# A change to a kernel

A Trainium2 kernel in raw Bass. Each change is traced through the code before it is run; then its result is given, and at the end why.

## The inputs

From the reference program:

~~~python
D_MODEL = 1024
BATCH = 1
SEQ = 512
DEPTH = 1
DEC_BATCH = 1
DEC_SEQ = 64
PAST_LEN = 128
CHUNK = 64
H_M = 4
HD_M = 128
D_M = H_M * HD_M
CONV_W = 4
H_FOX = 8
HD_FOX = 64
D_FOX = H_FOX * HD_FOX
FOX_BLOCK = 128
H_MEM = 4
HD_MEM = 128
D_MEM = H_MEM * HD_MEM
N_MEM = 256
N_BRANCH = 3
SPLIT_SIZES = (D_M, D_M, D_M, D_M, H_M, H_M, D_FOX, D_FOX, D_FOX, H_FOX, D_MEM, N_BRANCH * D_MODEL)
N_IN = 4 * D_M + 2 * H_M + 3 * D_FOX + H_FOX + D_MEM + N_BRANCH * D_MODEL
PEER_HEADS = 8
PEER_DQ = 256
N_KEYS = 128
N_EXPERTS = N_KEYS * N_KEYS
PEER_TOPK = 16
PEER_BLOCK = 256
EPS = 1e-6
kernel_name = 'hybrid_mlstm_fox_peer_stream'
~~~

The reference program's inputs, by name, type and shape:

~~~text
x_prompt: float32 [1, 512, 1024]
x_sample: float32 [1, 64, 1024]
mem_prompt: float32 [1, 256, 1024]
cache_fox_k: float32 [1, 1, 128, 8, 64]
cache_fox_v: float32 [1, 1, 128, 8, 64]
cache_fox_lf: float32 [1, 1, 128, 8]
state_mlstm_c: float32 [1, 1, 4, 128, 128]
state_mlstm_n: float32 [1, 1, 4, 128]
state_mlstm_m: float32 [1, 1, 4]
state_conv: float32 [1, 1, 3, 1024]
cache_mem_k: float32 [1, 1, 256, 4, 128]
cache_mem_v: float32 [1, 1, 256, 4, 128]
norm_mix: float32 [1, 1024]
w_in: float32 [1, 1024, 7184]
conv_w: float32 [1, 4, 1024]
conv_b: float32 [1, 1024]
b_m_i: float32 [1, 4]
b_m_f: float32 [1, 4]
norm_m_head: float32 [1, 512]
b_fox_f: float32 [1, 8]
norm_mem: float32 [1, 1024]
w_mem_kv: float32 [1, 1024, 1024]
w_up_m: float32 [1, 512, 1024]
w_up_f: float32 [1, 512, 1024]
w_up_c: float32 [1, 512, 1024]
w_out: float32 [1, 1024, 1024]
norm_ffn: float32 [1, 1024]
peer_wq: float32 [1, 1024, 2048]
peer_keys: float32 [1, 8, 2, 128, 128]
peer_u: float32 [1, 16384, 1024]
peer_v: float32 [1, 16384, 1024]
norm_final: float32 [1024]
~~~

## The kernel

This version passes the check below. Parts that the changes do not touch are left out, as marked.

~~~python
from contextlib import ExitStack
import concourse.bass as bass
from concourse import mybir
F32 = mybir.dt.float32
BF16 = mybir.dt.bfloat16
U32 = mybir.dt.uint32
ALU = mybir.AluOpType
ACT = mybir.ActivationFunctionType
AX = mybir.AxisListType
P = 128
D = 1024
KT = D // P
TP, TS = 512, 64
T = TP + TS
HALF = T // 2
NTT = 5
NMEM = 256
PAST = 128
HM, HF, HC = 4, 8, 4
FD = 64
NB = 3
EPS = 1e-6
NPH = 8
NKEY = 128
TOPK = 16
NHC = NPH * 2
NCH = 128
# ... lines 28 to 48 stand in the diff
NBLK = T // TBLK
GT = 4
BODY = RING
# ... lines 52 to 56 left out
N_MD, N_MA = 13, 13
def attention_items():
    items = [("fox", 2 * hp + hh, qi) for hp in range(HF // 2) for qi in range(NTT) for hh in range(2)]
    return items + [("mem", h, qi) for h in range(HC) for qi in range(NTT)]
def out_slot(kind, h):
    return h // 2 if kind == "fox" else 4 + h
def columns(kind, qi):
    if kind == "mem":
        return NMEM
    return (qi + 1) * P if qi < 4 else PAST + TS
def scale_of(kind):
    return FD ** -0.5 if kind == "fox" else 128 ** -0.5
# ... lines 69 to 74 stand in the diff
        BASE = (nc.sbuf_base + 63) // 64 * 64
        used = [BASE]
        def place(name, offset, shape, dt):
            return nc.alloc_sbuf_tensor_at(name, shape, dt, offset=offset)
# ... lines 79 to 86 left out
        def sem(name):
            return ctx.enter_context(nc.semaphore(name))
        ps = ctx.enter_context(nc.psum_tensor("ps", [P, 8, 512], F32))
        xT = sb("xT", [P, KT, T], F32)
        act_hi = sb("act_hi", [P, KT, T], BF16)
        act_lo = sb("act_lo", [P, KT, T], BF16)
        raw = sb("raw", [P, RAW, 1024], F32)
        w_hi = sb("w_hi", [P, RING, 1024], BF16)
        w_lo = sb("w_lo", [P, RING, 1024], BF16)
        par = sb("par", [P, N_PAR], F32)
        ones = sb("ones", [P, P], F32)
        ident = sb("ident", [P, P], F32)
# ... lines 99 to 102 left out
        epsb = sb("epsb", [P, 1], F32)
        oneb = sb("oneb", [P, 1], F32)
        ARENA = used[0]
        proj = place("proj", ARENA, [P, 24, T], F32)
        proj_b = place("proj_b", ARENA, [P, 24, 2, T], BF16)
# ... lines 108 to 114 left out
        mv = sb("mv", [P, NTT, 512], F32)
        fv = sb("fv", [P, NTT, 512], F32)
        qz = place("qz", V0, [P, 2, 2, T], F32)
        mg_hi = place("mg_hi", V0, [P, KT, T], BF16)
        mg_lo = place("mg_lo", V0 + KT * T * 2, [P, KT, T], BF16)
# ... lines 120 to 125 left out
        kpast = sb("kpast", [P, HF // 2, PAST], F32)
        vpast = sb("vpast", [P, 512], F32)
        W0 = used[0]
        wk = sb("wk", [P, 5, T], F32)
        R0 = used[0]
        lsig = sb("lsig", [40, T], F32)
        m_row = sb("m_row", [4, T], F32)
        nM = sb("nM", [4, T], F32)
# ... lines 134 to 139 stand in the diff
        sm = sb("sm", [P, 2, TS], F32)
        ws = sb("ws", [P, 8], F32)
        c0 = sb("c0", [P, HM, P], F32)
        n0 = sb("n0", [P, HM], F32)
        m0b = sb("m0b", [P, HM], F32)
        m0 = sb("m0", [4, 1], F32)
        xs = place("xs", W0 + 2 * T * 4, [P, KT, 3 + TS], F32)
        assert used[0] <= nc.sbuf_usable_end, used[0] - nc.sbuf_usable_end
        S = place("S", ARENA, [P, NTT, NHC, NKEY], F32)
# ... lines 149 to 180 left out
        Hb = sb("Hb", [P, 2, GRP, T], F32)
        wb = sb("wb", [P, 2, T], F32)
        fin_sq = sb("fin_sq", [P, KT, T], F32)
# ... lines 184 to 189 stand in the diff
        keys_in = sem("keys_in")
        consts, filled = sem("consts"), sem("filled")
        n_sq, n_ssq, n_rms, n_inv = sem("n_sq"), sem("n_ssq"), sem("n_rms"), sem("n_inv")
        n_scaled, n_hi, n_lo = sem("n_scaled"), sem("n_hi"), sem("n_lo")
        t_evac, nat_evac = sem("t_evac"), sem("nat_evac")
        row_dve, row_act, c_turned, cS_ready = sem("row_dve"), sem("row_act"), sem("c_turned"), sem("cS_ready")
        xs_ready, conv_step, conv_y, conv_done = sem("xs_ready"), sem("conv_step"), sem("conv_y"), sem("conv_done")
        early_out, late_out, conv_out = sem("early_out"), sem("late_out"), sem("conv_out")
        m_bc, m_s, m_arg, m_exp, m_mask = sem("m_bc"), sem("m_s"), sem("m_arg"), sem("m_exp"), sem("m_mask")
        m_sw, m_acc, m_act, m_dve, m_ssq = sem("m_sw"), sem("m_acc"), sem("m_act"), sem("m_dve"), sem("m_ssq")
        m_kt, m_st = sem("m_kt"), sem("m_st")
        q_apart, cum_zero = sem("q_apart"), sem("cum_zero")
# ... lines 202 to 209 stand in the diff
        b_col, b_hot, b_prod, b_evac, b_written = (
            sem("b_col"), sem("b_hot"), sem("b_prod"), sem("b_evac"), [sem("b_written0"), sem("b_written1")])
        h_written = [sem("h_written0"), sem("h_written1")]
        gh_in = [sem("gh_in0"), sem("gh_in1")]
        gelu_done, w_mul, w_hi_done, w_lo_done = sem("gelu_done"), sem("w_mul"), sem("w_hi_done"), sem("w_lo_done")
        v_ready, acc_done = sem("v_ready"), sem("acc_done")
        y_out = sem("y_out")
        items = attention_items()
# ... lines 218 to 297 left out
        def _(act):
# ... lines 299 to 324 left out
            def high_half(n, k, load_count=None):
                act.wait_ge(raw_loaded[k % RAW], load_count)
                act.activation(w_hi[:, k % RING, :], raw[:, k % RAW, :], ACT.Copy).then_inc(hi_ready, 1)
            def high_unit(n):
                if n >= RING:
                    act.wait_ge(unit_used, n - RING + 1)
                high_half(n, n, 16 * (n // RAW + 1))
# ... lines 332 to 342 left out
            root(1, wk[:, 1, :].rearrange("p (a b) -> p a b", a=2), ps[:, 0:2, 0:HALF])
            for n in range(RAW, RING):
                high_unit(n)
            high(1, mix_h, act_hi)
# ... lines 347 to 383 stand in the diff
            act.dma_start(o["m_p"], m_row[:, TP - 1:TP]).then_inc(late_out, 16)
# ... lines 385 to 390 stand in the diff
                    rows = P if j < 4 else TS
                    act.wait_ge(m_arg, q + 1)
                    buf = wk[0:rows, j % 2, 0:n]
                    act.activation(buf, buf, ACT.Exp).then_inc(m_exp, 1)
                    if j == 0:
                        act.wait_ge(m_bc, h + 1)
                        act.activation(sm[:, 0, :], ps[:, 3, 0:TS], ACT.Exp, bias=m0b[:, h:h + 1]).then_inc(m_act, 1)
                        act.activation(wk[:, 2, 0:TP], ps[:, 4, :], ACT.Exp, scale=-1.0).then_inc(m_act, 1)
                        act.activation(wk[:, 2, TP:T], ps[:, 3, TS:2 * TS], ACT.Exp, scale=-1.0).then_inc(m_act, 1)
                        act.wait_ge(m_dve, N_MD * h + 1)
# ... lines 401 to 422 stand in the diff
                act.wait_ge(a_tr, i + 1)
                if i >= 2:
                    act.wait_ge(a_pv, i - 1)
                dst = wk[:, 2 + i % 2, 0:512]
                if qi < 4:
                    act.activation(dst[:, 0:nb * P], ps[:, 2 + i % 2, 0:nb * P], ACT.Copy).then_inc(a_pt, 1)
                elif kind == "mem":
                    act.activation(dst.rearrange("p (b t) -> p b t", b=4)[:, 0:2, 0:TS],
                                   ps[:, 2 + i % 2, :].rearrange("p (b t) -> p b t", b=4)[:, 0:2, 0:TS],
                                   ACT.Copy).then_inc(a_pt, 1)
                else:
                    act.activation(dst[:, 0:TS], ps[:, 2 + i % 2, 0:TS], ACT.Copy)
                    act.activation(dst[0:TS, P:P + TS], ps[0:TS, 2 + i % 2, P:P + TS], ACT.Copy).then_inc(a_pt, 1)
            def out_high(i):
                kind, h, qi = items[i]
# ... lines 438 to 446 stand in the diff
                act.wait_ge(a_neg, i + 1)
                if i >= 2:
                    act.wait_ge(a_tr, i - 1)
                act.activation(wk[0:n, i % 2, 0:cols], ps[0:n, i % 2, 0:cols], ACT.Exp,
                               bias=st[0:n, i % 2, 0:1], scale=scale_of(kind),
# ... lines 452 to 491 stand in the diff
            act.dma_start(keys[:, :, :], a["keysT"]).then_inc(keys_in, 16)
            root(2, wk[:, 1, :].rearrange("p (a b) -> p a b", a=2), ps[:, 4:6, 0:HALF])
            high(2, proj[:, 8:8 + KT, :], act_hi)
            for q in range(NHC):
                n = U_WQ + q
                act.wait_ge(unit_used, n + 1)
# ... lines 498 to 573 left out
        def _(dve):
            def norm(i, x, col, rs, h, hi, lo):
# ... lines 576 to 578 left out
                for k in range(KT + 1):
                    if k < KT:
                        dve.scalar_tensor_tensor(out=h[:, k, :], in0=x[:, k, :], scalar=par[:, col + k:col + k + 1],
                                                 in1=rs, op0=ALU.mult, op1=ALU.mult).then_inc(n_scaled, 1)
                    if k and hi is not None:
                        dve.wait_ge(n_hi, KT * i + k)
                        dve.tensor_tensor(lo[:, k - 1, :], h[:, k - 1, :], hi[:, k - 1, :], ALU.subtract).then_inc(n_lo, 1)
            dve.wait_ge(par_in, 16)
            norm(0, mem_x, C_MEM, wk[:, 0, 0:NMEM], mem_h, mem_hi, mem_lo)
            norm(1, xT, C_MIX, wk[:, 1, :], mix_h, act_hi, act_lo)
# ... lines 589 to 599 stand in the diff
            dve.wait_ge(xs_ready, 1)
            step = 0
            for c in range(KT):
                y = wk[:, 3 + c % 2, :]
                w = [par[:, C_CW + 8 * j + c:C_CW + 8 * j + c + 1] for j in range(4)]
                if c >= 2:
                    dve.wait_ge(conv_done, c - 1)
                dve.tensor_scalar(y, proj[:, c, :], w[3], par[:, C_CB + c:C_CB + c + 1], ALU.mult,
                                  ALU.add).then_inc(conv_step, 1)
                step += 1
                for j in range(1, 4):
# ... lines 611 to 613 left out
                    last = dve.scalar_tensor_tensor(out=y[:, TP:T], in0=xs[:, c, 3 - j:3 - j + TS], scalar=w[3 - j],
# ... lines 615 to 623 left out
            two = lambda x: x.rearrange("p (a b) -> p a b", a=2)
# ... lines 625 to 651 left out
            for h in range(HM):
# ... lines 653 to 665 left out
                def weigh(j):
# ... lines 667 to 669 left out
                    buf = wk[0:rows, j % 2, :]
# ... lines 671 to 678 left out
                dve.wait_ge(m_act, N_MA * h + 1)
                dve.tensor_tensor(sm[:, 1, :], sm[:, 0, :], proj[:, MQ + h, TP:T], ALU.mult).then_inc(m_dve, 1)
# ... lines 681 to 683 left out
                        argument(j + 2)
                dve.wait_ge(m_act, N_MA * h + 8)
                dve.tensor_tensor(wk[:, 3, :], wk[:, 3, :], wk[:, 2, :], ALU.max).then_inc(m_dve, 1)
# ... lines 687 to 694 stand in the diff
                dve.scalar_tensor_tensor(out=wk[:, 4, :], in0=wk[:, 4, :], scalar=par[:, C_HEAD + h:C_HEAD + h + 1],
                                         in1=wk[:, 2, :], op0=ALU.mult, op1=ALU.mult).then_inc(m_dve, 1)
                dve.wait_ge(m_dve, md + 8)
                dve.wait_ge(m_act, N_MA * h + 12)
# ... lines 699 to 707 stand in the diff
                dve.tensor_tensor(proj_b[:, MO + h, 1, :], wk[:, 4, :], proj_b[:, MO + h, 0, :],
                                  ALU.subtract).then_inc(m_dve, 1)
                dve.wait_ge(m_st, h + 1)
                dve.tensor_copy(proj[:, MQ + h, 0:P + 1], ps[:, 2, 0:P + 1]).then_inc(m_dve, 1)
                dve.scalar_tensor_tensor(out=proj[:, MQ + h, 256:256 + P], in0=c0[:, h, :], scalar=ws[:, 5:6],
                                         in1=ps[:, 2, 256:256 + P], op0=ALU.mult, op1=ALU.add)
                dve.scalar_tensor_tensor(out=proj[:, MQ + h, 384:385], in0=n0[:, h:h + 1], scalar=ws[:, 5:6],
                                         in1=ps[:, 2, 384:385], op0=ALU.mult, op1=ALU.add).then_inc(m_dve, 1)
            def maxima(i):
                kind, h, qi = items[i]
                n, cols = P if qi < 4 else TS, columns(kind, qi)
# ... lines 719 to 721 left out
                dve.reduce_max(st[0:n, i % 2, 3:4], ps[0:n, i % 2, 0:cols], AX.X).then_inc(a_max, 1)
                dve.wait_ge(a_max, i + 1)
                dve.tensor_scalar(st[0:n, i % 2, 0:1], st[0:n, i % 2, 3:4], -scale_of(kind), None,
                                  ALU.mult).then_inc(a_neg, 1)
            def out_low(i):
                kind, h, qi = items[i]
# ... lines 728 to 737 stand in the diff
                    last = dve.tensor_copy(qz[rows, hp % 2, hh, :], proj[rows, FQ + hp, :])
                last.then_inc(q_apart, 1)
            dve.memset(qz[FD:P, :, 0, :], 0.0)
# ... lines 741 to 744 left out
            for i in range(len(items)):
                kind, h, qi = items[i]
                n, cols = P if qi < 4 else TS, columns(kind, qi)
# ... lines 748 to 754 left out
                dve.tensor_scalar(wk[0:n, i % 2, 0:cols], wk[0:n, i % 2, 0:cols], st[0:n, i % 2, 2:3], None,
                                  ALU.mult).then_inc(a_norm, 1)
                if i >= 2:
                    out_low(i - 2)
            out_low(len(items) - 2)
# ... lines 760 to 784 stand in the diff
                                  ALU.add).then_inc(x2_ready, 1)
            dve.wait_ge(x2_ready, KT)
            norm(2, xT, C_FFN, wk[:, 1, :], proj[:, 8:8 + KT, :], act_hi, act_lo)
# ... lines 788 to 917 left out
        def _(pe):
# ... lines 919 to 925 left out
            def tile(slot, rhs_hi, rhs_lo, bank, kts=KT, width=P, c0_=0, n=HALF, halves=2, ready=None):
                for k in range(kts):
                    if ready is not None:
                        pe.wait_ge(n_lo, ready + k + 1)
                    col = k * width + c0_
                    for w, x in ((w_hi, rhs_hi), (w_hi, rhs_lo), (w_lo, rhs_hi)):
                        for half in range(halves):
                            last = pe.matmul(ps[:, bank + half, 0:n], w[:, slot, col:col + P],
                                             x(k)[:, half * n:(half + 1) * n],
                                             start=(k == 0 and w is w_hi and x is rhs_hi),
                                             stop=(k == kts - 1 and w is w_lo))
                return last
            def natural(first, u, hi, lo, frames, banks):
                n = first + u
                pe.wait_ge(lo_ready, n + 1)
                for (f0, nf), bank in zip(frames, banks):
                    for k2 in range(2):
                        k = 2 * u + k2
                        for x, w in ((hi, w_hi), (lo, w_hi), (hi, w_lo)):
                            last = pe.matmul(ps[0:nf, bank, :], x[:, k, f0:f0 + nf],
# ... lines 946 to 948 left out
            a_hi, a_lo = (lambda k: act_hi[:, k, :]), (lambda k: act_lo[:, k, :])
            pe.wait_ge(consts, 8)
            sums(0, mem_sq, [ps[:, 4, 0:NMEM]], NMEM)
            sums(1, mix_sq, [ps[:, 0, 0:HALF], ps[:, 1, 0:HALF]], HALF)
            pe.wait_ge(n_rms, 2)
            for q in range(N_MEMK):
                pe.wait_ge(lo_ready, q + 1)
                if q >= 2:
                    pe.wait_ge(t_evac, q - 1)
                tile(q % RING, lambda k: mem_hi[:, k, :], lambda k: mem_lo[:, k, :], 2 * (q % 2), n=NMEM,
                     halves=1, ready=None if q else 0).then_inc(unit_used, 1)
# ... lines 960 to 982 stand in the diff
            last.then_inc(c_turned, 1)
            pe.wait_ge(row_dve, 16)
            pe.wait_ge(cS_ready, 2)
            pe.wait_ge(conv_done, KT)
            pe.wait_ge(small_in, 9 * 16)
            for h in range(HM):
                pick = ident[0:4, h:h + 1].broadcast_to((4, P))
                qT, kT = proj[:, MQ + h, :], proj[:, MK + h, :]
# ... lines 991 to 996 left out
                def scores(j):
# ... lines 998 to 1000 left out
                    if j < 4:
                        pe.matmul(ps[:, j % 2, 0:TP - P * j], kT[:, P * j:P * (j + 1)], qT[:, P * j:TP],
# ... lines 1003 to 1033 stand in the diff
                        pe.matmul(ps[:, 2, col:col + (P if col == 0 else 1)], wk[:, 0, P * j:P * (j + 1)], rhs(j),
                                  start=(j == 0), stop=(j == 3))
                pe.matmul(ps[:, 2, 256:256 + P], wk[0:TS, 1, 0:P], mv[0:TS, 4, P * h:P * (h + 1)], start=True, stop=True)
                pe.matmul(ps[:, 2, 384:385], wk[0:TS, 1, 0:P], ones[0:TS, 0:1], start=True, stop=True).then_inc(m_st, 1)
            def att_scores(i):
                kind, h, qi = items[i]
                n, cols = P if qi < 4 else TS, columns(kind, qi)
                out = ps[0:n, i % 2, 0:cols]
# ... lines 1042 to 1060 left out
            def att_values(i):
                kind, h, qi = items[i]
                n, cols = P if qi < 4 else TS, columns(kind, qi)
# ... lines 1064 to 1067 left out
                for b, (s0, ns) in enumerate(blocks):
                    last = pe.transpose(ps[0:ns, 2 + i % 2, b * P:b * P + n], wk[0:n, i % 2, s0:s0 + ns], ident[0:n, 0:n])
                last.then_inc(a_tr, 1)
            def att_out(i):
                kind, h, qi = items[i]
                n, cols = P if qi < 4 else TS, columns(kind, qi)
# ... lines 1074 to 1080 left out
                for b, (s0, ns) in enumerate(blocks):
                    if kind == "mem":
                        v = (mvN if qi < 4 else vc)[:, b, P * h:P * (h + 1)]
                    elif qi < 4:
                        v = fv[:, b, FD * h:FD * (h + 1)]
                    else:
                        v = vpast[:, FD * h:FD * (h + 1)] if b == 0 else fv[0:TS, 4, FD * h:FD * (h + 1)]
                    last = pe.matmul(ps[r0:r0 + rows, 4 + x % 2, 0:n], v, wk[0:ns, 2 + i % 2, b * P:b * P + n],
                                     start=(b == 0), stop=(b == len(blocks) - 1))
# ... lines 1090 to 1124 stand in the diff
                if j >= 2:
                    pe.wait_ge(x2_ready, j - 1)
                tile(n % RING, lambda k: mg_hi[:, k, :], lambda k: mg_lo[:, k, :], 2 * (j % 2)).then_inc(unit_used, 1)
            sums(2, proj[:, 0:KT, :], [ps[:, 4, 0:HALF], ps[:, 5, 0:HALF]], HALF)
            def key_scores(q):
# ... lines 1130 to 1132 left out
                for t in range(NTT):
                    n = P if t < 4 else TS
                    bank, col = (4 + 2 * (q % 2), t * P) if t < 4 else (5 + 2 * (q % 2), 0)
                    last = pe.matmul(ps[0:n, bank, col:col + NKEY], qr[:, q % 2, t * P:t * P + n], keys[:, q, :],
# ... lines 1137 to 1225 left out
def kernel(**x):
# ... lines 1227 to 1234 left out
    def tiles(w, width=P):
        k, c = w.shape
        return w.reshape(k // P, P, c // width, width).transpose(2, 1, 0, 3).reshape(c // width, P, -1)
    def pairs(w):
        return w.reshape(4, 2, P, 512).transpose(0, 2, 1, 3).reshape(4, P, 1024)
    w_in = x["w_in"][0]
    bounds = np.cumsum([0, 512, 512, 512, 512, HM, HM, 512, 512, 512, HF, 512, NB * D])
    mq, mk, mv, mo, mi, mf, fq, fk, fv, ff, cq, gates = [w_in[:, s:e] for s, e in zip(bounds[:-1], bounds[1:])]
    small = np.zeros((D, P), f32)
    small[:, 0:HM], small[:, 32:32 + HF], small[:, 64:64 + HM] = mf, ff, mi
# ... lines 1245 to 1258 stand in the diff
    for col, name in ((C_MIX, "norm_mix"), (C_FFN, "norm_ffn"), (C_FIN, "norm_final"), (C_MEM, "norm_mem")):
        par[:, col:col + KT] = channels(x[name].reshape(-1))
    par[:, C_HEAD:C_HEAD + HM] = channels(x["norm_m_head"][0])
    par[:, C_CW:C_CW + 32] = x["conv_w"][0].reshape(4, KT, P).transpose(2, 0, 1).reshape(P, 32)
    par[:, C_CB:C_CB + KT] = channels(x["conv_b"][0])
    par[0:HM, C_ZB], par[32:32 + HF, C_ZB], par[64:64 + HM, C_IB] = x["b_m_f"][0], x["b_fox_f"][0], x["b_m_i"][0]
# ... lines 1265 to 1292 left out
    y, fk = rows(r["y"]), rows(r["fk"])
# ... lines 1294 to 1307 left out
    return tuple(np.ascontiguousarray(v) for v in out)
~~~

## The check

Each version is built for the chip and then run in the instruction-level simulator with its race detector on. The run must end, and the outputs must be finite and agree with the reference within bounds. A version can fail by a data race, a semaphore race, a deadlock, NaN or inf, wrong values, a read of memory that it has not written, or a refusal by the build. The simulator fills memory that was never written with NaN and refuses most reads of bytes that still belong to an earlier tile. The race detector takes semaphore waits and drains, with what follows from them, as order. Queue order serves between TensorE's matmuls and transposes, except in the row-tile case below; on another engine it does not order a compute instruction's write after an earlier compute instruction's read, whatever the distance. It also counts as data races, when nothing orders them, two engines on one PSUM bank and 32-partition quadrant, reads included; two matmuls from different row tiles of one tiling mode into one bank and quadrant; and two Pool instructions in which different Q7 cores both read or both write the same 16 partitions, the cores being counted from each operand's start partition. A wait on an engine's compute instruction covers its earlier compute instructions. Most reads of SBUF or PSUM bytes last written under another tensor's name are refused, padding included.

## Change 1, to the kernel above

~~~diff
--- before.py
+++ after.py
@@ -28,21 +28,27 @@
 GRP = 4
 NG = NCH // GRP
 SQRT_HM = 128 ** -0.5
-N_MEMK, N_MEMV, N_T, N_MV, N_FV, N_SMALL = 4, 4, 24, 4, 4, 1
+N_MEMK, N_MEMV, N_T, N_SMALL, N_MV, N_FV = 4, 4, 8, 1, 4, 4
 U_MEMV = N_MEMK
 U_T = U_MEMV + N_MEMV
-U_MV = U_T + N_T
+U_SMALL = U_T + N_T
+U_MV = U_SMALL + N_SMALL
 U_FV = U_MV + N_MV
-U_SMALL = U_FV + N_FV
-U_MERGE = U_SMALL + N_SMALL
+U_FILL = U_FV + N_FV
 N_JP = 4
-N_PER_JP = NB + 2 * NB
-U_OUT = U_MERGE + N_JP * N_PER_JP
+N_PROJ, N_GATE = 16, N_JP * 2 * NB
+U_MERGE = U_FILL + N_PROJ + N_GATE
+U_OUT = U_MERGE + N_JP * NB
 U_WQ = U_OUT + KT
 U_PEER = U_WQ + NHC
 U_V = U_PEER + NCH
 RAW, RING = 4, 8
 MQ, MK, FQ, FK, CQ, MO = 0, 4, 8, 12, 16, 20
+FILL_SLOTS = [MO + k for k in range(4)] + [FQ + k for k in range(12)]
+PRE_TILES = 4
+PIECE = 8
+H_PIECES = (N_PROJ - PRE_TILES) * 6 // HM
+GATE_SLOTS = 8
 C_MIX, C_FFN, C_FIN, C_MEM, C_HEAD, C_CW, C_CB, C_ZB, C_IB = 0, 8, 16, 24, 32, 36, 68, 76, 77
 N_PAR = 78
 TBLK = 96
@@ -69,6 +75,15 @@
 def out_index(i):
     nf = HF * NTT
     return i // 2 if i < nf else nf // 2 + i - nf
+def gate_pieces(i):
+    n, total = (HF + HC) * NTT, 6 * N_GATE
+    return range(6 * N_PROJ + total * i // n, 6 * N_PROJ + total * (i + 1) // n)
+def gate_halves(i):
+    return [p // 3 for p in gate_pieces(i) if p % 3 == 2]
+def acc_slot(j):
+    return CQ + j % 4
+def merged_count(j):
+    return 4 * (j // 2) + 3 + j % 2
 def program(nc, a, o):
     ctx = ExitStack()
     with ctx:
@@ -134,6 +149,7 @@
         cum = sb("cum", [P, 704], F32)
         c_row = sb("c_row", [4, T], F32)
         cS = sb("cS", [P, NTT, HM], F32)
+        stage = place("stage", R0, [P, 2, T], F32)
         zrow = place("zrow", W0, [40, T], F32)
         trow = place("trow", W0 + 2304, [40, T], F32)
         st = sb("st", [P, 2, 4], F32)
@@ -184,6 +200,7 @@
         fin_y = sb("fin_y", [P, KT, T], F32)
         gd = nc.dram_tensor("gd", (NBLK, P, NCH, TBLK), F32, kind="Internal").ap()
         hd = nc.dram_tensor("hd", (NCH, P, T), F32, kind="Internal").ap()
+        gz = nc.dram_tensor("gz", (N_GATE, P, T), F32, kind="Internal").ap()
         raw_loaded = [sem(f"raw_loaded{i}") for i in range(RAW)]
         hi_ready, lo_ready, unit_used = sem("hi_ready"), sem("lo_ready"), sem("unit_used")
         mem_in, x_in, par_in, small_in, cw_in = sem("mem_in"), sem("x_in"), sem("par_in"), sem("small_in"), sem("cw_in")
@@ -202,8 +219,11 @@
         a_sc, a_max, a_neg, a_exp = sem("a_sc"), sem("a_max"), sem("a_neg"), sem("a_exp")
         a_rcp, a_norm, a_tr, a_pt = sem("a_rcp"), sem("a_norm"), sem("a_tr"), sem("a_pt")
         a_pv, a_oh, a_ol = sem("a_pv"), sem("a_oh"), sem("a_ol")
-        g_ready, g_evac, g_prod, g_acc, g_mhi, g_mlo = (
-            sem("g_ready"), sem("g_evac"), sem("g_prod"), sem("g_acc"), sem("g_mhi"), sem("g_mlo"))
+        g_ready, g_sig, g_prod, g_acc, g_mhi, g_mlo = (
+            sem("g_ready"), sem("g_sig"), sem("g_prod"), sem("g_acc"), sem("g_mhi"), sem("g_mlo"))
+        fill_half, fill_evac = sem("fill_half"), sem("fill_evac")
+        gate_out = [sem("gate_out0"), sem("gate_out1")]
+        gate_in = [sem(f"gate_in{i}") for i in range(GATE_SLOTS)]
         x2_ready = sem("x2_ready")
         q_evac, s_ready, s_evac = sem("q_evac"), sem("s_ready"), sem("s_evac")
         tk, tk_exp, tk_turned, soft, paired = sem("tk"), sem("tk_exp"), sem("tk_turned"), sem("soft"), sem("paired")
@@ -347,37 +367,60 @@
             for n in range(RING, RING + U_T):
                 high_unit(n)
             act.activation(mvN[:, :, :], ps[:, 4:6, :], ACT.Copy).then_inc(nat_evac, 1)
-            with act.Fori(0, N_T // RING) as i:
-                for k in range(RING):
-                    act.wait_ge(unit_used, i * RING + U_T + k + 1)
-                    high_half(None, U_T + k, i * 32 + 16 * ((U_T + RING + k) // RAW + 1))
+            for n in range(U_T, U_T + N_T):
+                high_unit(n + RING)
             act.wait_ge(t_evac, N_MEMK + N_T)
             act.dma_start(o["conv_p"], proj[:, 0:KT, TP - 3:TP]).then_inc(conv_out, 16)
             act.dma_start(o["conv_s"], proj[:, 0:KT, T - 3:T]).then_inc(conv_out, 16)
-            act.dma_start(o["fk"], proj[:, FK:FK + 4, :]).then_inc(early_out, 16)
             act.dma_start(o["memk"], mkT[:, :, :]).then_inc(early_out, 16)
             act.wait_ge(nat_evac, 1)
             act.dma_start(o["memv"], mvN[:, :, :]).then_inc(early_out, 16)
-            for first, buf in ((U_MV, mv), (U_FV, fv)):
+            high_unit(U_SMALL + RING)
+            def silu(c):
+                act.wait_ge(conv_y, c + 1)
+                act.activation(proj[:, c, :], wk[:, 3 + c % 2, :], ACT.Silu).then_inc(conv_done, 1)
+            for first, buf, convs in ((U_MV, mv, range(0, 4)), (U_FV, fv, range(4, 7))):
                 for n in range(first, first + 4):
                     high_unit(n + RING)
-                if buf is fv:
-                    act.wait_ge(conv_out, 2 * 16)
-                    for c in range(KT):
-                        act.wait_ge(conv_y, c + 1)
-                        act.activation(proj[:, c, :], wk[:, 3 + c % 2, :], ACT.Silu).then_inc(conv_done, 1)
+                act.wait_ge(conv_out, 2 * 16)
+                for c in convs:
+                    silu(c)
                 act.activation(buf[:, 0:4, :], ps[:, 4:8, :], ACT.Copy).then_inc(nat_evac, 1)
                 act.activation(buf[0:TS, 4, :], ps[0:TS, 2 if buf is mv else 3, :], ACT.Copy).then_inc(nat_evac, 1)
-            high_unit(U_SMALL + RING)
+            silu(7)
             act.wait_ge(nat_evac, 5)
             act.dma_start(o["fv_p"], fv[:, 0:4, :]).then_inc(early_out, 16)
             act.dma_start(o["fv_s"], fv[0:TS, 4, :]).then_inc(early_out, 16)
+            def fill_out(f):
+                t, half = f // 2, f % 2
+                if half:
+                    act.wait_ge(unit_used, U_FILL + t + 1)
+                else:
+                    act.wait_ge(fill_half, t + 1)
+                cols = slice(half * HALF, (half + 1) * HALF)
+                g = t - N_PROJ
+                if g < 0:
+                    dst = proj[:, FILL_SLOTS[t], cols]
+                else:
+                    dst = stage[:, g % 2, cols]
+                    if g == 0 and not half:
+                        act.wait_ge(late_out, 6 * 16)
+                    if g >= 2 and not half:
+                        act.wait_ge(gate_out[g % 2], g // 2 * 16)
+                act.activation(dst, ps[:, 6 + half, 0:HALF], ACT.Copy).then_inc(fill_evac, 1)
+                if half:
+                    if g >= 0:
+                        act.wait_ge(fill_evac, f + 1)
+                        act.dma_start(gz[g], stage[:, g % 2, :]).then_inc(gate_out[g % 2], 16)
+                    high_unit(U_FILL + t + RING)
             act.wait_ge(row_dve, 2)
             act.activation(trow[:, :], zrow[:, :], ACT.Abs).then_inc(row_act, 1)
             act.wait_ge(row_act, 1)
             act.activation(trow[:, :], trow[:, :], ACT.Exp, scale=-1.0).then_inc(row_act, 1)
             act.wait_ge(row_act, 2)
             act.activation(trow[:, :], trow[:, :], ACT.Ln, bias=oneb[0:40, 0:1]).then_inc(row_act, 1)
+            for f in range(2 * PRE_TILES):
+                fill_out(f)
             act.wait_ge(row_dve, 16)
             act.dma_start(o["lf_p"], lsig[32:40, 0:TP]).then_inc(late_out, 16)
             act.dma_start(o["lf_s"], lsig[32:40, TP:T]).then_inc(late_out, 16)
@@ -385,6 +428,7 @@
             act.dma_start(o["m_s"], m_row[:, T - 1:T]).then_inc(late_out, 16)
             act.wait_ge(small_in, 9 * 16)
             for h in range(HM):
+                f0 = 2 * PRE_TILES + h * (H_PIECES // 3)
                 for j in range(5):
                     q = 5 * h + j
                     n = TP - P * j if j < 4 else TS
@@ -401,22 +445,28 @@
                         act.activation(ws[:, 0:4], cS[:, 0:4, h], ACT.Exp, bias=ws[:, 6:7]).then_inc(m_act, 1)
                         act.activation(ws[0:TS, 4:5], cS[0:TS, 4, h:h + 1], ACT.Exp, bias=ws[0:TS, 7:8]).then_inc(m_act, 1)
                         act.activation(ws[:, 5:6], m0b[:, h:h + 1], ACT.Exp, bias=ws[:, 7:8]).then_inc(m_act, 1)
+                        fill_out(f0)
+                    if j in (2, 3):
+                        fill_out(f0 + j - 1)
                 act.wait_ge(m_acc, 5 * h + 5)
-                act.activation(wk[:, 3, 0:TP], ps[:, 6, :], ACT.Abs).then_inc(m_act, 1)
-                act.activation(wk[:, 3, TP:T], ps[:, 7, TS:2 * TS], ACT.Abs).then_inc(m_act, 1)
+                act.activation(wk[:, 3, 0:TP], ps[:, 5, :], ACT.Abs).then_inc(m_act, 1)
+                act.activation(wk[:, 3, TP:T], ps[:, 3, 320:320 + TS], ACT.Abs).then_inc(m_act, 1)
+                fill_out(f0 + 3)
                 act.wait_ge(m_dve, N_MD * h + 6)
                 act.activation(wk[:, 2, :], wk[:, 4, :], ACT.Square).then_inc(m_act, 1)
+                fill_out(f0 + 4)
                 act.wait_ge(m_ssq, h + 1)
                 act.activation(wk[:, 2, 0:TP], ps[:, 0, :], ACT.Sqrt, bias=epsb[:, 0:1], scale=1.0 / P).then_inc(m_act, 1)
-                act.activation(wk[:, 2, TP:T], ps[:, 1, 0:TS], ACT.Sqrt, bias=epsb[:, 0:1], scale=1.0 / P).then_inc(m_act, 1)
+                act.activation(wk[:, 2, TP:T], ps[:, 3, 384:384 + TS], ACT.Sqrt, bias=epsb[:, 0:1], scale=1.0 / P).then_inc(m_act, 1)
                 act.activation(wk[:, 3, :], proj[:, MO + h, :], ACT.Sigmoid).then_inc(m_act, 1)
                 act.wait_ge(m_dve, N_MD * h + 9)
                 act.activation(proj_b[:, MO + h, 0, :], wk[:, 4, :], ACT.Copy).then_inc(m_act, 1)
+                fill_out(f0 + 5)
             act.wait_ge(m_dve, N_MD * HM)
             act.dma_start(o["cn_p"], proj[:, 0:HM, 0:P + 1]).then_inc(late_out, 16)
             act.dma_start(o["cn_s"], proj[:, 0:HM, 256:256 + P + 1]).then_inc(late_out, 16)
-            act.wait_ge(late_out, 6 * 16)
-            act.wait_ge(early_out, 5 * 16)
+            act.wait_ge(fill_evac, 2 * N_PROJ)
+            act.dma_start(o["fk"], proj[:, FK:FK + 4, :]).then_inc(early_out, 16)
             def copy_turned(i):
                 kind, h, qi = items[i]
                 nb = (qi + 1 if qi < 4 else 2) if kind == "fox" else 2
@@ -438,9 +488,13 @@
                 if kind == "fox" and h % 2 == 0:
                     return
                 slot, n = out_slot(kind, h), P if qi < 4 else TS
+                if i == 1:
+                    act.wait_ge(late_out, 6 * 16)
                 act.wait_ge(a_pv, i + 1)
                 act.activation(proj_b[:, slot, 0, qi * P:qi * P + n], ps[:, 4 + out_index(i) % 2, 0:n],
                                ACT.Copy).then_inc(a_oh, 1)
+            def load_gate(r):
+                act.dma_start(proj[:, FQ + r % GATE_SLOTS, :], gz[r]).then_inc(gate_in[r % GATE_SLOTS], 16)
             for i in range(len(items)):
                 kind, h, qi = items[i]
                 n, cols = P if qi < 4 else TS, columns(kind, qi)
@@ -452,40 +506,44 @@
                                accum_out=st[0:n, i % 2, 1:2]).then_inc(a_exp, 1)
                 if i >= 1:
                     copy_turned(i - 1)
+                    for f in gate_halves(i - 1):
+                        fill_out(f)
                 if i >= 2:
                     out_high(i - 2)
+                if i == HF * NTT + 6:
+                    act.wait_ge(early_out, 5 * 16)
+                    act.wait_ge(a_pv, HF * NTT)
+                    for b in range(2):
+                        act.wait_ge(gate_out[b], GATE_SLOTS // 2 * 16)
+                    for r in range(GATE_SLOTS):
+                        load_gate(r)
             copy_turned(len(items) - 1)
+            for f in gate_halves(len(items) - 1):
+                fill_out(f)
             out_high(len(items) - 2)
             out_high(len(items) - 1)
-            for jp in range(N_JP):
-                for u in range(N_PER_JP):
-                    n = U_MERGE + jp * N_PER_JP + u
-                    if u < NB:
-                        for j2 in range(2):
-                            r = jp * 12 + 2 * u + j2
-                            if j2:
-                                act.wait_ge(unit_used, n + 1)
-                            else:
-                                act.wait_ge(g_ready, jp * NB + u + 1)
-                            if jp:
-                                act.wait_ge(g_prod, 6 * (jp - 1) + 3 * j2 + u + 1)
-                            act.activation(proj[:, 8 + 2 * u + j2, :].rearrange("p (a b) -> p a b", a=2),
-                                           ps[:, 2 * (r % 2):2 * (r % 2) + 2, 0:HALF], ACT.Copy).then_inc(g_evac, 1)
+            for b in range(2):
+                act.wait_ge(gate_out[b], N_GATE // 2 * 16)
+            def merged_high(j):
+                act.wait_ge(g_acc, merged_count(j))
+                act.activation(mg_hi[:, j, :], proj[:, acc_slot(j), :], ACT.Copy).then_inc(g_mhi, 1)
+            for r in range(N_GATE):
+                gate = proj[:, FQ + r % GATE_SLOTS, :]
+                act.wait_ge(gate_in[r % GATE_SLOTS], 16 * (r // GATE_SLOTS + 1))
+                act.activation(gate, gate, ACT.Sigmoid).then_inc(g_sig, 1)
+                if r >= 2 and r + GATE_SLOTS - 2 < N_GATE:
+                    if (r - 2) % 6 < 2:
+                        act.wait_ge(g_prod, r - 1)
                     else:
-                        r = jp * 12 + 6 + (u - NB)
-                        m = jp * 6 + (u - NB)
-                        act.wait_ge(unit_used, n + 1)
-                        if m >= 2:
-                            act.wait_ge(g_prod, m - 1)
-                        act.activation(proj[:, 14 + m % 2, :].rearrange("p (a b) -> p a b", a=2),
-                                       ps[:, 2 * (r % 2):2 * (r % 2) + 2, 0:HALF], ACT.Sigmoid).then_inc(g_evac, 1)
-                    high_unit(n + RING)
-                    if u >= NB and (u - NB) % NB == 0 and jp * 2 + (u - NB) // NB > 0:
-                        j = jp * 2 + (u - NB) // NB - 1
-                        act.wait_ge(g_acc, 2 * (j + 1))
-                        act.activation(mg_hi[:, j, :], proj[:, 16 + j % 2, :], ACT.Copy).then_inc(g_mhi, 1)
-            act.wait_ge(g_acc, 2 * KT)
-            act.activation(mg_hi[:, KT - 1, :], proj[:, 16 + (KT - 1) % 2, :], ACT.Copy).then_inc(g_mhi, 1)
+                        act.wait_ge(g_acc, 4 * ((r - 2) // 6) + (r - 2) % 6 - 1)
+                    load_gate(r + GATE_SLOTS - 2)
+                if r % 2:
+                    high_unit(U_MERGE + r // 2 + RING)
+                if r % 6 == 1 and r > 6:
+                    for j2 in range(2):
+                        merged_high((r // 6 - 1) * 2 + j2)
+            for j in range(KT - 2, KT):
+                merged_high(j)
             for n in range(U_OUT, U_WQ):
                 high_unit(n + RING)
             square(xT, proj[:, 0:KT, :], lambda k: (x2_ready, k + 1))
@@ -589,11 +647,10 @@
             for q in range(N_MEMK):
                 dve.wait_ge(unit_used, q + 1)
                 dve.tensor_copy(mkT[:, q, :], ps[:, 2 * (q % 2), 0:NMEM]).then_inc(t_evac, 1)
-            with dve.Fori(0, N_T // RING) as i:
-                for k in range(RING):
-                    dve.wait_ge(unit_used, i * RING + U_T + k + 1)
-                    dve.tensor_copy(proj[:, bass.ds(i * RING + k, 1), :].rearrange("p o (a b) -> p (o a) b", a=2),
-                                    ps[:, 2 * (k % 2):2 * (k % 2) + 2, 0:HALF]).then_inc(t_evac, 1)
+            for k in range(N_T):
+                dve.wait_ge(unit_used, U_T + k + 1)
+                dve.tensor_copy(proj[:, k, :].rearrange("p (a b) -> p a b", a=2),
+                                ps[:, 2 * (k % 2):2 * (k % 2) + 2, 0:HALF]).then_inc(t_evac, 1)
             dve.wait_ge(t_evac, N_MEMK + N_T)
             dve.wait_ge(cw_in, 16)
             dve.tensor_copy(xs[:, :, 3:3 + TS], proj[:, 0:KT, TP:T]).then_inc(xs_ready, 1)
@@ -687,8 +744,8 @@
                 dve.wait_ge(m_dve, md + 3)
                 dve.reciprocal(wk[:, 3, :], wk[:, 3, :]).then_inc(m_dve, 1)
                 dve.wait_ge(m_dve, md + 4)
-                dve.tensor_tensor(wk[:, 4, 0:TP], ps[:, 5, :], wk[:, 3, 0:TP], ALU.mult).then_inc(m_dve, 1)
-                dve.tensor_tensor(wk[:, 4, TP:T], ps[:, 7, 0:TS], wk[:, 3, TP:T], ALU.mult).then_inc(m_dve, 1)
+                dve.tensor_tensor(wk[:, 4, 0:TP], ps[:, 4, :], wk[:, 3, 0:TP], ALU.mult).then_inc(m_dve, 1)
+                dve.tensor_tensor(wk[:, 4, TP:T], ps[:, 3, 256:256 + TS], wk[:, 3, TP:T], ALU.mult).then_inc(m_dve, 1)
                 dve.wait_ge(m_act, N_MA * h + 11)
                 dve.reciprocal(wk[:, 2, :], wk[:, 2, :]).then_inc(m_dve, 1)
                 dve.wait_ge(m_dve, md + 7)
@@ -699,9 +756,9 @@
                 dve.tensor_tensor(wk[:, 4, :], wk[:, 4, :], wk[:, 3, :], ALU.mult).then_inc(m_dve, 1)
                 dve.wait_ge(m_kt, h + 1)
                 for j in range(4):
-                    dve.tensor_scalar(wk[:, 0, j * P:(j + 1) * P], ps[:, 4, j * P:(j + 1) * P], ws[:, j:j + 1], SQRT_HM,
+                    dve.tensor_scalar(wk[:, 0, j * P:(j + 1) * P], ps[:, 1, j * P:(j + 1) * P], ws[:, j:j + 1], SQRT_HM,
                                       ALU.mult, ALU.mult)
-                dve.tensor_scalar(wk[0:TS, 1, 0:P], ps[0:TS, 3, 128:256], ws[0:TS, 4:5], SQRT_HM, ALU.mult,
+                dve.tensor_scalar(wk[0:TS, 1, 0:P], ps[0:TS, 2, 0:P], ws[0:TS, 4:5], SQRT_HM, ALU.mult,
                                   ALU.mult).then_inc(m_dve, 1)
                 dve.wait_ge(m_act, N_MA * h + 13)
                 dve.wait_ge(m_dve, md + 9)
@@ -728,10 +785,12 @@
                 if kind == "fox" and h % 2 == 0:
                     return
                 slot, n, x = out_slot(kind, h), P if qi < 4 else TS, out_index(i)
+                if i == 1:
+                    dve.wait_ge(late_out, 6 * 16)
                 dve.wait_ge(a_oh, x + 1)
                 dve.tensor_tensor(proj_b[:, slot, 1, qi * P:qi * P + n], ps[:, 4 + x % 2, 0:n],
                                   proj_b[:, slot, 0, qi * P:qi * P + n], ALU.subtract).then_inc(a_ol, 1)
-            dve.wait_ge(late_out, 6 * 16)
+            dve.wait_ge(fill_evac, 2 * N_PROJ)
             def queries_apart(hp):
                 for hh in range(2):
                     rows = slice(FD * hh, FD * hh + FD)
@@ -760,25 +819,29 @@
             out_low(len(items) - 1)
             def merged_low(j):
                 dve.wait_ge(g_mhi, j + 1)
-                dve.tensor_tensor(mg_lo[:, j, :], proj[:, 16 + j % 2, :], mg_hi[:, j, :], ALU.subtract).then_inc(g_mlo, 1)
-            for j in range(KT):
-                jp, j2 = j // 2, j % 2
-                acc = proj[:, 16 + j % 2, :]
-                for b in range(NB):
-                    m = 3 * j + b
-                    if b == 0 and j >= 2:
-                        dve.wait_ge(g_mlo, j - 1)
+                dve.tensor_tensor(mg_lo[:, j, :], proj[:, acc_slot(j), :], mg_hi[:, j, :], ALU.subtract).then_inc(g_mlo, 1)
+            for r in range(N_GATE):
+                jp, b, j2 = r // 6, r % 6 // 2, r % 2
+                gate = proj[:, FQ + r % GATE_SLOTS, :]
+                acc = proj[:, acc_slot(2 * jp + j2), :]
+                if b == 0 and jp >= 2:
+                    dve.wait_ge(g_mlo, 2 * (jp - 2) + j2 + 1)
+                dve.wait_ge(g_sig, r + 1)
+                if j2:
+                    dve.wait_ge(unit_used, U_MERGE + r // 2 + 1)
+                else:
+                    dve.wait_ge(g_ready, r // 2 + 1)
+                dve.tensor_tensor(two((gate if b else acc)), ps[:, 2 * (r % 4):2 * (r % 4) + 2, 0:HALF], two(gate),
+                                  ALU.mult).then_inc(g_prod, 1)
+                if b:
+                    dve.wait_ge(g_prod, r + 1)
                     if b == 2:
-                        dve.wait_ge(g_acc, 2 * j + 1)
-                    dve.wait_ge(g_evac, jp * 12 + 6 + 3 * j2 + b + 1)
-                    dst = acc if b == 0 else proj[:, 17 + b, :]
-                    dve.tensor_tensor(dst, proj[:, 14 + m % 2, :], proj[:, 8 + 2 * b + j2, :], ALU.mult).then_inc(g_prod, 1)
-                    if b:
-                        dve.wait_ge(g_prod, m + 1)
-                        dve.tensor_tensor(acc, acc, dst, ALU.add).then_inc(g_acc, 1)
-                if j:
-                    merged_low(j - 1)
-            merged_low(KT - 1)
+                        dve.wait_ge(g_acc, 4 * jp + j2 + 1)
+                    dve.tensor_tensor(acc, acc, gate, ALU.add).then_inc(g_acc, 1)
+                if b == 1 and jp:
+                    merged_low(2 * (jp - 1) + j2)
+            for j in range(KT - 2, KT):
+                merged_low(j)
             for j in range(KT):
                 dve.wait_ge(unit_used, U_OUT + j + 1)
                 dve.tensor_tensor(two(xT[:, j, :]), ps[:, 2 * (j % 2):2 * (j % 2) + 2, 0:HALF], two(xT[:, j, :]),
@@ -960,23 +1023,38 @@
             for u in range(N_MEMV):
                 natural(U_MEMV, u, mem_hi, mem_lo, [(0, P), (P, P)], [4, 5])
             pe.wait_ge(n_lo, 2 * KT)
-            with pe.Fori(0, N_T // RING) as i:
-                for k in range(RING):
-                    pe.wait_ge(lo_ready, i * RING + U_T + k + 1)
-                    pe.wait_ge(t_evac, i * RING + N_MEMK + k - 1)
-                    tile((U_T + k) % RING, a_hi, a_lo, 2 * (k % 2)).then_inc(unit_used, 1)
+            for k in range(N_T):
+                pe.wait_ge(lo_ready, U_T + k + 1)
+                pe.wait_ge(t_evac, N_MEMK + k - 1)
+                tile((U_T + k) % RING, a_hi, a_lo, 2 * (k % 2)).then_inc(unit_used, 1)
+            pe.wait_ge(lo_ready, U_SMALL + 1)
+            pe.wait_ge(t_evac, N_MEMK + N_T)
+            tile(U_SMALL % RING, a_hi, a_lo, 0).then_inc(unit_used, 1)
             frames = [(t * P, P) for t in range(4)] + [(TP, TS)]
             pe.wait_ge(nat_evac, 1)
-            pe.wait_ge(t_evac, N_MEMK + N_T)
             for u in range(N_MV):
                 natural(U_MV, u, act_hi, act_lo, frames, [4, 5, 6, 7, 2])
             pe.wait_ge(nat_evac, 3)
             for u in range(N_FV):
                 natural(U_FV, u, act_hi, act_lo, frames, [4, 5, 6, 7, 3])
-            pe.wait_ge(lo_ready, U_SMALL + 1)
-            tile(U_SMALL % RING, a_hi, a_lo, 0).then_inc(unit_used, 1)
+            pe.wait_ge(nat_evac, 5)
+            def fill(p):
+                f, part = p // 3, p % 3
+                n, half = U_FILL + f // 2, f % 2
+                if part == 0:
+                    pe.wait_ge(lo_ready, n + 1)
+                    if f >= 2:
+                        pe.wait_ge(fill_evac, f - 1)
+                for m in range(part * PIECE, (part + 1) * PIECE):
+                    k = m // 3
+                    w, x = ((w_hi, act_hi), (w_hi, act_lo), (w_lo, act_hi))[m % 3]
+                    last = pe.matmul(ps[:, 6 + half, 0:HALF], w[:, n % RING, k * P:(k + 1) * P],
+                                     x[:, k, half * HALF:(half + 1) * HALF], start=(m == 0), stop=(m == 3 * KT - 1))
+                if part == 2:
+                    last.then_inc(unit_used if half else fill_half, 1)
+            for p in range(6 * PRE_TILES):
+                fill(p)
             pe.wait_ge(row_dve, 8)
-            pe.wait_ge(nat_evac, 5)
             for t in range(NTT):
                 n = P if t < 4 else TS
                 last = pe.transpose(ps[0:n, 2, 4 * t:4 * t + 4], c_row[:, t * P:t * P + n], ident[0:4, 0:4])
@@ -1003,31 +1081,40 @@
                                   start=True, stop=True).then_inc(m_s, 1)
                     else:
                         pe.matmul(ps[0:TS, 0, 0:TS], kT[:, TP:T], qT[:, TP:T], start=True, stop=True).then_inc(m_s, 1)
+                p0 = 6 * PRE_TILES + h * H_PIECES
                 scores(0)
                 scores(1)
+                for p in range(3):
+                    fill(p0 + p)
+                pe.wait_ge(m_act, N_MA * h + 3)
                 for j in range(5):
                     pe.wait_ge(m_sw, 5 * h + j + 1)
                     if j < 4:
                         sw = wk[:, j % 2, 0:TP - P * j]
-                        pe.matmul(ps[:, 5, P * j:TP], mv[:, j, P * h:P * (h + 1)], sw, start=(j == 0), stop=(j == 3))
-                        pe.matmul(ps[:, 6, P * j:TP], ones[:, :], sw, start=(j == 0), stop=(j == 3)).then_inc(m_acc, 1)
+                        pe.matmul(ps[:, 4, P * j:TP], mv[:, j, P * h:P * (h + 1)], sw, start=(j == 0), stop=(j == 3))
+                        pe.matmul(ps[:, 5, P * j:TP], ones[:, :], sw, start=(j == 0), stop=(j == 3)).then_inc(m_acc, 1)
                     else:
                         sw = wk[0:TS, 0, 0:TS]
                         pe.wait_ge(m_dve, N_MD * h + 2)
-                        pe.matmul(ps[:, 7, 0:TS], mv[0:TS, 4, P * h:P * (h + 1)], sw, start=True, stop=False)
-                        pe.matmul(ps[:, 7, 0:TS], c0[:, h, :], sm[:, 1, :], start=False, stop=True)
-                        pe.matmul(ps[:, 7, TS:2 * TS], ones[0:TS, :], sw, start=True, stop=False)
-                        pe.matmul(ps[:, 7, TS:2 * TS], n0[:, h:h + 1].broadcast_to((P, P)), sm[:, 1, :], start=False,
+                        pe.matmul(ps[:, 3, 256:256 + TS], mv[0:TS, 4, P * h:P * (h + 1)], sw, start=True, stop=False)
+                        pe.matmul(ps[:, 3, 256:256 + TS], c0[:, h, :], sm[:, 1, :], start=False, stop=True)
+                        pe.matmul(ps[:, 3, 320:320 + TS], ones[0:TS, :], sw, start=True, stop=False)
+                        pe.matmul(ps[:, 3, 320:320 + TS], n0[:, h:h + 1].broadcast_to((P, P)), sm[:, 1, :], start=False,
                                   stop=True).then_inc(m_acc, 1)
                     if j + 2 < 5:
                         scores(j + 2)
-                pe.wait_ge(m_act, N_MA * h + 3)
+                    for p in range(2):
+                        fill(p0 + 3 + 2 * j + p)
                 for j in range(4):
-                    pe.transpose(ps[:, 4, P * j:P * (j + 1)], kT[:, P * j:P * (j + 1)], ident[:, :])
-                pe.transpose(ps[0:TS, 3, 128:256], kT[:, TP:T], ident[:, :]).then_inc(m_kt, 1)
+                    pe.transpose(ps[:, 1, P * j:P * (j + 1)], kT[:, P * j:P * (j + 1)], ident[:, :])
+                pe.transpose(ps[0:TS, 2, 0:P], kT[:, TP:T], ident[:, :]).then_inc(m_kt, 1)
+                for p in range(13, 16):
+                    fill(p0 + p)
                 pe.wait_ge(m_act, N_MA * h + 9)
                 pe.matmul(ps[:, 0, :], ones[:, :], wk[:, 2, 0:TP], start=True, stop=True)
-                pe.matmul(ps[:, 1, 0:TS], ones[:, :], wk[:, 2, TP:T], start=True, stop=True).then_inc(m_ssq, 1)
+                pe.matmul(ps[:, 3, 384:384 + TS], ones[:, :], wk[:, 2, TP:T], start=True, stop=True).then_inc(m_ssq, 1)
+                for p in range(16, H_PIECES):
+                    fill(p0 + p)
                 pe.wait_ge(m_dve, N_MD * h + 10)
                 for col, rhs in ((0, lambda j: mv[:, j, P * h:P * (h + 1)]), (P, lambda j: ones[:, 0:1])):
                     for j in range(4):
@@ -1090,35 +1177,34 @@
                 last.then_inc(a_pv, 1)
             pe.wait_ge(m_dve, N_MD * HM)
             pe.wait_ge(m_act, N_MA * HM)
+            pe.wait_ge(fill_evac, 2 * N_PROJ)
             att_scores(0)
             for i in range(len(items)):
                 if i + 1 < len(items):
                     att_scores(i + 1)
+                pieces = list(gate_pieces(i))
+                fill(pieces[0])
                 att_values(i)
+                for p in pieces[1:]:
+                    fill(p)
                 if i >= 1:
                     att_out(i - 1)
             att_out(len(items) - 1)
             branch_slot = [MO, 0, 4]
             pe.wait_ge(a_ol, HF * NTT // 2 + HC * NTT)
-            for jp in range(N_JP):
-                for u in range(N_PER_JP):
-                    n = U_MERGE + jp * N_PER_JP + u
-                    pe.wait_ge(lo_ready, n + 1)
-                    if u < NB:
-                        s0 = branch_slot[u]
-                        for j2 in range(2):
-                            r = jp * 12 + 2 * u + j2
-                            if r >= 2:
-                                pe.wait_ge(g_evac, r - 1)
-                            last = tile(n % RING, lambda k: proj_b[:, s0 + k, 0, :], lambda k: proj_b[:, s0 + k, 1, :],
-                                        2 * (r % 2), kts=4, width=2 * P, c0_=j2 * P)
-                            last.then_inc(unit_used if j2 else g_ready, 1)
-                    else:
-                        r = jp * 12 + 6 + (u - NB)
-                        pe.wait_ge(g_evac, r - 1)
-                        tile(n % RING, a_hi, a_lo, 2 * (r % 2)).then_inc(unit_used, 1)
+            pe.wait_ge(fill_evac, 2 * (N_PROJ + N_GATE))
+            for u in range(N_JP * NB):
+                n, s0 = U_MERGE + u, branch_slot[u % NB]
+                pe.wait_ge(lo_ready, n + 1)
+                for j2 in range(2):
+                    r = 2 * u + j2
+                    if r >= 4:
+                        pe.wait_ge(g_prod, r - 3)
+                    last = tile(n % RING, lambda k: proj_b[:, s0 + k, 0, :], lambda k: proj_b[:, s0 + k, 1, :],
+                                2 * (r % 4), kts=4, width=2 * P, c0_=j2 * P)
+                    last.then_inc(unit_used if j2 else g_ready, 1)
             pe.wait_ge(g_mlo, KT)
-            pe.wait_ge(g_evac, 12 * N_JP)
+            pe.wait_ge(g_prod, N_GATE)
             for j in range(KT):
                 n = U_OUT + j
                 pe.wait_ge(lo_ready, n + 1)
@@ -1245,14 +1331,14 @@
     memkv = x["w_mem_kv"][0]
     gate_units = tiles(gates)
     up_units = [tiles(x[n][0], 2 * P) for n in ("w_up_m", "w_up_f", "w_up_c")]
-    merge = []
+    merge, gate_order = [], []
     for jp in range(N_JP):
         merge += [up_units[b][jp] for b in range(NB)]
-        merge += [gate_units[b * KT + 2 * jp + j2] for j2 in range(2) for b in range(NB)]
+        gate_order += [gate_units[b * KT + 2 * jp + j2] for b in range(NB) for j2 in range(2)]
     units = np.concatenate([
         tiles(memkv[:, :512]), pairs(memkv[:, 512:]),
-        tiles(np.concatenate([mq, mk, fq, fk, cq, mo], axis=1)), pairs(mv), pairs(fv), tiles(small),
-        np.stack(merge), tiles(x["w_out"][0]), tiles(x["peer_wq"][0]),
+        tiles(np.concatenate([mq, mk], axis=1)), tiles(small), pairs(mv), pairs(fv),
+        tiles(np.concatenate([mo, fq, fk, cq], axis=1)), np.stack(gate_order), np.stack(merge), tiles(x["w_out"][0]), tiles(x["peer_wq"][0]),
     ])
     assert units.shape == (U_PEER, P, 1024)
     par = np.zeros((P, N_PAR), f32)
~~~

### Trace

1. Hunks, in order.
- Constants: units become memk 0–3, memv 4–7, q/k 8–15, small 16, mv 17–20, fv 21–24, fill 25–64, merge 65–76, out 77.
- Helpers: gate pieces, accumulator slots and merged counts.
- `stage` is placed at R0. DRAM `gz` is added, with `g_sig`, `fill_half`, `fill_evac`, `gate_out[2]` and `gate_in[8]`.
- ACT: the Fori is unrolled, `silu` is spread out, `fill_out` is added, mLSTM banks are renumbered, waits before attention move, `load_gate` is added and the merge is rewritten.
- DVE: the same bank renumbering, moved `late_out` waits, a new merge.
- PE: small goes earlier, `fill` uses banks 6 and 7, mLSTM moves into banks 0–5, and the merge uses all eight banks.
- Host: the weight order.

2. Unit order. Old U_OUT was 41 + 36 = 77; new is 25 + 40 + 12 = 77, so totals agree. ACT calls `high_unit` for 8–15, 16–23, 24, 25–28, 29–32, 33–72 (fills), 73–84 (merge) and 85–92, with no gap or repeat. The host gives mo, fq, fk, cq, matching `FILL_SLOTS` 20–23 then 8–19. `gate_order` is (jp, b, j2), matching r = 6jp + 2b + j2.

3. Front end. Tile k waits `t_evac` ≥ 3 + k, so k=0 waits 3, which covers memk q=2 in bank 0. Small goes to banks 0–1 after `t_evac` 12, and mv/fv use 4–7, 2 and 3, so small's result is not overwritten. Could ACT and DVE lock over `silu`? silu(0) follows `high_unit(28)`, which needs unit_used 21, supplied by mv on PE without any conv. DVE conv c waits `conv_done` c−1 and ACT issues silu 0–3, 4–6, 7 in order. No cycle appears. The reader of small and the low-half loop are left out.

4. `fill` before the heads. f=0 and 1 use banks 6 and 7 after `nat_evac` 5; f=2 waits `fill_evac` 1; f=7 waits 6. So f−2, the last owner of the bank, is evacuated. ACT reaches `fill_out(0)` after `row_dve` 2 and its three row activations. PE turns `c_row` only after the eight fills, and ACT asks for `row_dve` 16 only after its eight evacuations. Neither waits on the other's later work.

5. Fills in a head, h=0: f0=8, p0=24. Pieces 0–2 finish f8; j=0 does 3,4; j=1 does 5,6; j=2 does 7,8; j=3 does 9,10; j=4 does 11,12. Piece 6 (f10) needs f8 evacuated, at ACT j=0. Piece 9 (f11) needs f9, at ACT j=2, whose exp needs `m_acc` 1, issued at PE j=0. Piece 12 (f12) needs f10, at ACT j=3, whose exp needs `m_acc` 2, issued at PE j=1. Piece 15 (f13) needs f11, after the Abs pair, which needs only `m_acc` 5. Pieces 16–17 follow the ssq matmuls, and ACT takes f13 after its last Copy. The last head ends at piece 24 + 72 = 96 = 6·16. The chain moves.

6. mLSTM banks. Bank 4 held the broadcast read by `scale=-1.0`; PE now waits `m_act` 13h+3 before writing it. Bank 3 columns 256–383 are written at j=4: ACT's bank 3 reads are under that same wait, and `m_sw` 5h+5 puts the arguments behind. In bank 3 the group at 256 is complete before the second `start=True` at 320 clears bits; clearing does not remove data, as the Trainium skill's PSUM page states.

7. Could ACT and DVE collide in bank 3? ACT's Abs of 320–383 is `m_act` +8; DVE waits +8 before the maximum, and reads 256–319 two steps later. Ssq to column 384 waits `m_act` +9, whose Square waits `m_dve` +6, the bank 3 read. DVE resumes after `m_act` +11, both Sqrts. All pairs are ordered.

8. Banks 1 and 2: transposes follow `m_sw` 5h+5, so scores(3) and the arguments are consumed. State matmuls into bank 2 wait `m_dve` +10, the increment on the read of `ps[0:TS, 2, 0:P]`, after the four bank 1 reads. That also covers the next head's scores(1). The next head's preamble wait is left out; PE's own +10 wait, with DVE behind `m_act` +11, already covers banks 0, 1, 3, 4 and 5.

9. Fill destinations. MO slots are read by Sigmoid on ACT itself; the wait on `m_dve` 13h+6 comes from DVE after a later `m_act`, so the earlier Copies are complete. DVE, PE and the fk DMA wait `fill_evac` 32 before reading FQ, FK or CQ.

10. Removed waits. `late_out` protected lsig, m_row and proj 0–3. Attention writes slot 0 first at item 1: `if i == 1` comes after the even-head return, but item 1 has h=1, so the wait is reached on both engines. `stage` is 2·576·4 = 4608 bytes, exactly lsig plus m_row, and its first write waits `late_out` 96. Both halves are written before the DMA reads under that name. `early_out` still has five DMAs: memk, memv, fv_p, fv_s, fk.

11. Gate fills: 144 pieces over 60 items, two or three each. Item 0 has 96,97; item 1 has 98,99, so f=32 evacuates at ACT i=2. A fill f starts four pieces after f−2 ended, hence in a later item; ACT evacuates that at i, after exp(i) and `copy_turned(i-1)`, neither needing PE's current fill. Each `gate_out` parity has one DMA in flight, because g waits 16·(g//2) first.

12. Loads at item 46: `a_pv` 40 ends all FK matmuls and, through `q_apart`, DVE's FQ copies, `early_out` 80 ends fk's DMA, and 64 on each `gate_out` lands gz 0–7. Waiting 192 precedes loads 8–23. At r=2 load 8 reuses slot 0 after `g_prod` 1; at r=4 load 10 waits `g_acc` 1; at r=17 load 23 takes slot 7, rr=15, `g_acc` 4·2+3−1 = 10, the add of r=15. Exact.

13. Merge. PE r=4 waits `g_prod` 1 for banks 0–1; r=23 waits 20. Banks 0–7 are free at first through `a_ol` 40 and `fill_evac` 80. DVE r=2 multiplies, waits `g_prod` 3, adds; r=4 waits `g_acc` 1, r=5 waits 2. ACT at r=7 waits counts 3 and 4 for j=0,1; DVE lowers them at r=8,9. r=12 reuses CQ+0 after `g_mlo` 1. `two(gate)` has one PSUM and one SBUF input, legal for VectorE. The out units wait `g_prod` 24 and `g_mlo` 8.

14. Nothing printed fails. The riskiest new access is PE reusing bank 3 beside ACT and DVE reads; `pe.wait_ge(m_act, N_MA * h + 3)` with `m_sw` 5h+5 closes it. What remains is in unseen lines, chiefly any late reader of lsig or m_row. The forecast is a pass.

Verdict before the run: it passes the check (chance of passing: 85 in 100).

### Result

The version passed the check.

## Why change 1 passed

A near version failed with a data race:

~~~text
RaceCondition: Single-core race (core 0)
WRITE(proj_64) without proper synchronization with prior op READ(proj_64) which is DVE instruction #551, but this WRITE is only synchronized with DVE instructions through #550. The current op is SDMA packets on HWDGE queue of Activation (qActDynamicHW) engines 0,1,2,3,4,5,6,7,8,9,10,11,12,13,14,15 (#60 on engine 0).
Prior Instruction I-4481 : DVE TensorTensor wait:S[g_prod]>=3 out=[dt.float32@proj_64_set+9216:[[13824, 128], [1, 576]]] in=[dt.float32@proj_64_set+9216:[[13824, 128], [1, 576]], dt.float32@proj_64_set+5760:[[13824, 128], [1, 576]]] op=AluOpType.add  update:S[g_acc]++1
[cut]
~~~

From that version to this one:

~~~diff
--- before.py
+++ after.py
@@ -533,5 +533,8 @@
                 act.activation(gate, gate, ACT.Sigmoid).then_inc(g_sig, 1)
                 if r >= 2 and r + GATE_SLOTS - 2 < N_GATE:
-                    act.wait_ge(g_prod, r - 1)
+                    if (r - 2) % 6 < 2:
+                        act.wait_ge(g_prod, r - 1)
+                    else:
+                        act.wait_ge(g_acc, 4 * ((r - 2) // 6) + (r - 2) % 6 - 1)
                     load_gate(r + GATE_SLOTS - 2)
                 if r % 2:
~~~

The place where the near version broke is the reuse of a gate slot. `load_gate(r + GATE_SLOTS - 2)` overwrites the slot of gate r−2, and DVE's last read of that slot depends on the branch.

For `b == 0`, the product is the only DVE reader, since it writes `acc`, so `g_prod` is enough. For later branches the product goes back into `gate`, and `tensor_tensor(acc, acc, gate, ALU.add)` reads it again. The version that passes waits there with `act.wait_ge(g_acc, 4 * ((r - 2) // 6) + (r - 2) % 6 - 1)`.

The near version waited only on `g_prod` r−1. Its message names a DVE add with `wait:S[g_prod]>=3`, reading offset 5760. That is 10·576, slot FQ+2, so the add for gate 2. The rejected write is a DMA on ACT's queue, so likely `load_gate(10)` at r=4, whose wait `g_prod` 3 is met by the product just before the add. Hence "only synchronized with DVE instructions through #550" while the add is #551. With the `g_acc` wait, the value 1 comes from that add itself.

The rule comes from the message and the stated check: a wait on an engine's compute instruction covers that instruction and its earlier compute instructions, not the next. On a chip the near version's DMA could overwrite the gate before the add reads it; not run.

The trace in hindsight. The forecast was right. Step 12 decided it: load 8 after `g_prod` 1, load 10 after `g_acc` 1, and load 23 at r=17 after `g_acc` 4·2+3−1 = 10, which is the add of r=15. All three recount correctly.

Step 14 named bank 3 as the riskiest access. The near run instead shows the gate slot as the tight place, which step 12 had already closed.

Steps 3, 6 and 8 touch left-out lines: the low-half loop, the argument code and the head's preamble. The pass settles these for the simulator, along with step 14's doubt about a late reader of lsig or m_row.

To carry over. When a DMA refills a slot whose consumer multiplies in place and then reads the result again, check for each branch that the refill's wait covers the last read, and not just the product.
